# A change to a kernel

A Trainium2 kernel in raw Bass. Each change is traced through the code before it is run; then its result is given, and at the end why.

## The inputs

From the reference program:

~~~python
D_MODEL = 1024
BATCH = 1
SEQ = 256
DEPTH = 1
D_FF = 2816
F_GROUPS = 4
F_GROUP_CH = 128
F_WIDTH = F_GROUPS * F_GROUP_CH
DA_HEADS = 4
DA_HEAD_DIM = 64
DA_V_DIM = 2 * DA_HEAD_DIM
QK_WIDTH = DA_HEADS * 2 * DA_HEAD_DIM
V_WIDTH = DA_HEADS * DA_V_DIM
GATE_WIDTH = 2 * D_MODEL
IN_WIDTH = F_WIDTH + 2 * QK_WIDTH + V_WIDTH + GATE_WIDTH
REL_BUCKETS = 32
REL_MAX_DIST = 128
Q_BLOCK = 128
NORM_EPS = 1e-6
SUBLN_EPS = 1e-5
DEPTH_2 = 2
CHUNK = 64
N_A_LAYERS = DEPTH_2 // 2
N_B_LAYERS = DEPTH_2 - N_A_LAYERS
A_WIDTH = 2 * D_MODEL
A_GROUP_LEN = 128
A_HEAD_CH = 128
A_HEADS = A_WIDTH // A_HEAD_CH
B_HEAD_DIM = 64
B_HEADS = D_MODEL // B_HEAD_DIM
B_WIDTH = B_HEADS * B_HEAD_DIM
B_PREV_CHUNKS = 8
B_BAND = (B_PREV_CHUNKS + 1) * CHUNK
B_LEFT_PAD = B_PREV_CHUNKS * CHUNK
REL_CLIP = 256
N_REL = 2 * REL_CLIP + 1
EPS = 1e-6
NEG_INF = -1e30
_drawn_inputs = setup_inputs
def setup_inputs(seed=0):
    out = dict(first_inputs(seed))
    for name, value in second_inputs(seed + 1).items():
        if name != "x":
            out[name + "_2"] = value
    return out
def setup_inputs(seed=0):
    import zlib
    import numpy as np
    out = dict(_drawn_inputs(seed))
    spreads = {}
    factors = {'ffn1_norm': 4.879,
     'mix_norm': 2.947,
     'lambda_k1': 8.0,
     'lambda_q2': 8.0,
     'subln_g': 7.006,
     'ffn2_norm': 6.946,
     'a_norm_g_2': 3.753,
     'a_ln_g_2': 8.0,
     'a_ln_b_2': 8.0,
     'kv_norm_g_2': 8.0,
     'b_norm_g_2': 8.0,
     'final_norm_g_2': 2.843}
    for name, (base, spread) in spreads.items():
        noise = np.random.default_rng([zlib.crc32(name.encode()), seed]).standard_normal(out[name].shape)
        drawn = base * np.exp(spread * noise) if base else spread * noise
        out[name] = __import__('jax').numpy.asarray(drawn.astype(out[name].dtype))
    for name, factor in factors.items():
        out[name] = (out[name] * factor).astype(out[name].dtype)
    return out
~~~

## The kernel

This version passes the check below. Parts that the changes do not touch are left out, as marked.

~~~python
from contextlib import ExitStack
import numpy as np
import concourse.bass as bass
from concourse import mybir
from concourse.alu_op_type import AluOpType as ALU
P = 128
TOK = 256
NT = TOK // P
D = 1024
KD = D // P
BC = 256
FF = 2816
NF = FF // BC
HEADS1, VDIM1, DH = 4, 128, 64
HEADS2 = 16
AW = 2048
CHUNK = 64
# ... lines 18 to 21 left out
BUCKETS = list(range(15, -1, -1)) + list(range(17, 32))
STEPS = [1 - n for n in N_FROM[::-1]] + N_FROM
NSTEP = len(STEPS)
# ... lines 25 to 43 left out
NTH = {b: n for n, b in enumerate(BLOCKS)}
NB = len(BLOCKS)
NRAW, NHL = 4, 4
LEAD = 3
LANDED, _of_slot = [], [0] * NRAW
for _n, _b in enumerate(BLOCKS):
    _of_slot[_n % NRAW] += 32 if _b[1] == "yab" else 16
# ... lines 51 to 61 stand in the diff
GAINS = ["ffn1_norm", "mix_norm", "ffn2_norm", "final_norm", "a_norm_g_2", "kv_norm_g_2", "b_norm_g_2",
         "final_norm_g_2"]
def rows_done(g, t, half=1):
    return 2 * UNITS.index((g, t)) + half + 1
def squares_done(g, t):
    return 2 * [u for u in UNITS if u[0] != 6].index((g, t)) + 2
SEMS = {
# ... lines 69 to 72 left out
    "ident": "identity (2 steps)", "half": "the exponent -1/2",
    "acc_end": "banks of ACC that TensorE has ended (3 a phase; the last one counts in used)",
    "res": "half rows of X that took ACC", "ssq": "half rows squared", "var": "variances for GpSimd",
# ... lines 76 to 82 stand in the diff
    "bias_dve": "VectorE's sums (3 heads a step)", "bias_acc": "GpSimd's additions for head 3",
    "bias_out": "heads 0 and 1 -> SBUF",
    "lam": "VectorE's steps of lambda", "lam_act": "exponentials of lambda",
    "m_q": "Q -> SBUF", "m_k": "K -> SBUF", "m_v": "V -> SBUF", "m_uf": "Fourier input -> SBUF",
    "m_s": "score banks", "m_add": "bias added", "m_max": "row maxima", "m_neg": "negated maxima",
    "m_exp": "exponentials", "m_rcp": "1 / row sums", "m_c2": "lambda / row sum", "m_t2": "second softmax scaled",
    "m_attn": "attention rows", "m_pT_ps": "attention transposed", "m_pT": "and in SBUF", "m_pv": "attention * V",
    "m_on": "o -> SBUF", "m_sq": "o squared", "m_ssq": "sums of o squared", "m_onn": "o normalised (4 a step)",
# ... lines 91 to 100 stand in the diff
    "b_pT_ps": "probabilities transposed (3)", "b_pTa": "banks G, U of them in SBUF (2)", "b_pTb": "bank R",
    "b_pv": "probabilities * V", "b_oz": "o / row sum (2)", "b_sz": "silu(z)", "b_ozz": "o * silu(z)",
    "b_ozT": "and transposed",
}
def build(nc, T, out):
    f32, f32r, i32 = mybir.dt.float32, mybir.dt.float32r, mybir.dt.int32
    ACT, AX = mybir.ActivationFunctionType, mybir.AxisListType
    ctx = ExitStack()
    with ctx:
        KB = 1024
        cursor = [-(-nc.sbuf_base // 64) * 64]
        def at(name, cols, dt, offset):
            return nc.alloc_sbuf_tensor_at(name, [P, cols], dt, offset=offset)
# ... lines 114 to 122 left out
        X = sb("residual", NT * D)
        XN = sb("xn", NT * D)
        xn1 = cursor[0] - 4 * D
        HH_LAST, HL_LAST = at("h_hi_last", 512, f32r, xn1), at("h_lo_last", 512, f32r, xn1 + 2 * KB)
        XT = [sb("xT_hi", KD * TOK, f32r), sb("xT_lo", KD * TOK, f32r)]
        GAIN = [sb("gain0", D), sb("gain1", D)]
        SA, SB, H = sb("stage_a", 512), sb("stage_b", 512), sb("h", 512)
        HH, HL = sb("h_hi", 512, f32r), sb("h_lo", 512, f32r)
        OSQ = at("o_squared", 512, f32, cursor[0] - 2 * KB)
        IDENT = sb("ident", P)
        ST = sb("stats", 112)
        HALF = sb("minus_half", 4)
        r0 = region(16 * KB)
        XK = [at("xTk_hi", KD * TOK, f32r, r0), at("xTk_lo", KD * TOK, f32r, r0 + 8 * KB)]
        FT = [at("fourierT_hi", 4 * TOK, f32r, r0), at("fourierT_lo", 4 * TOK, f32r, r0 + 4 * KB)]
        OT = [at("attnT_hi", 4 * TOK, f32r, r0 + 8 * KB), at("attnT_lo", 4 * TOK, f32r, r0 + 12 * KB)]
        VG = at("v_gelu", NT * AW, f32, r0)
        a0 = region(44 * KB)
# ... lines 141 to 152 left out
        SGN = [at(f"bias_sign{b}", 512, f32, r0 + b * 2 * KB) for b in range(4)]
        BASE = at("bias_base", HEADS1, f32, a0 + 43 * KB + 512)
# ... lines 155 to 172 stand in the diff
            return ap.rearrange("p (a c) -> p a c", a=a)
        def fbc(ap, n):
# ... lines 175 to 204 left out
        def hi(act, n):
            if n < NB:
                act.wait_ge(full[n % NRAW], LANDED[n])
                if n >= NHL:
                    act.wait_ge(S["used"], n - NHL + 1)
                act.activation(HI[n % NHL][:, :], RAW[n % NRAW][:, :], ACT.Copy).then_inc(S["hi"], 1)
        def lo(dve, n):
            if n < NB:
                dve.wait_ge(S["hi"], n + 1)
                dve.tensor_tensor(LO[n % NHL][:, :], RAW[n % NRAW][:, :], HI[n % NHL][:, :].bitcast(f32),
                                  ALU.subtract).then_inc(S["lo"], 1)
        def lo_half(dve, n, half):
            if half == 0:
                dve.wait_ge(S["hi"], n + 1)
            c = slice(half * KD * BC // 2, (half + 1) * KD * BC // 2)
            op = dve.tensor_tensor(LO[n % NHL][:, c], RAW[n % NRAW][:, c], HI[n % NHL][:, c].bitcast(f32), ALU.subtract)
            if half:
                op.then_inc(S["lo"], 1)
# ... lines 223 to 228 left out
        def to_features(pe, n, bank, x, k0=0, nk=KD, half_way=0):
# ... lines 230 to 241 left out
        def to_tokens(pe, n, bank, x, tiles=range(NT), half_way=0, ks=range(KD)):
# ... lines 243 to 257 left out
        def contract_part(pe, ph, i, t, halves=(0, 1)):
# ... lines 259 to 275 left out
        def contract_last(pe, ph, q=None):
# ... lines 277 to 289 left out
        def transposes(pe, q, t):
            g = q if q < 3 else q + 1
            for half in range(2):
                b = 2 * t + half
                pe.wait_ge(S["xn"], rows_done(g, t, half))
                for k in range(4):
                    c = t * D + (4 * half + k) * P
                    end = pe.transpose(xt_bank(q, b)[:, k * P:(k + 1) * P], XN[:, c:c + P], IDENT[:, :])
                end.then_inc(S["xt_ps"], 1)
        def pe_ffn(pe, ph, q, after=None):
# ... lines 300 to 433 left out
        def pe_gates(pe):
# ... lines 435 to 469 left out
            for i in range(2, 4):
# ... lines 471 to 473 left out
                if i == 2:
# ... lines 475 to 524 stand in the diff
            for bank, heads in ((G, (0, 2)), (U, (1, 3))):
# ... lines 526 to 530 left out
                end.then_inc(S["b_s"], 1)
            pe.wait_ge(S["hl"], H0["chunk"] + i)
# ... lines 533 to 562 left out
        def b_ozT(pe, i):
            pe.wait_ge(S["b_ozz"], i + 1)
            for r in range(2):
                for qt in range(NT):
                    end = pe.transpose(R[:, r * TOK + qt * P:r * TOK + (qt + 1) * P],
# ... lines 568 to 574 stand in the diff
                if i == 0:
                    pe.wait_ge(S["xt_lo"], 16 + 1)
                    to_tokens(pe, n, M, XK, (0,), half_way=16 + 2)
                    transposes(pe, 4, 1)
                    pe.wait_ge(S["xt_lo"], 16 + 3)
                    to_tokens(pe, n, M, XK, (1,), half_way=16 + 4).then_inc(S["used"], 1)
# ... lines 581 to 622 left out
        def half_row(t, c):
            return slice(t * D + c * 512, t * D + (c + 1) * 512)
        def square(act, g, t, c):
            act.activation(SA[:, :] if (t, c) == (1, 0) else XN[:, half_row(t, c)], X[:, half_row(t, c)], ACT.Square,
                           scale=D ** -0.5,
                           accum_out=ST[:, 4 * g + 2 * t + c:4 * g + 2 * t + c + 1]).then_inc(S["ssq"], 1)
        def variance(dve, g, t):
            dve.wait_ge(S["ssq"], squares_done(g, t))
            c = RS_COL["norm", g, t][0]
            k = 4 * g + 2 * t
            dve.tensor_scalar(ST[:, c:c + 1], ST[:, k:k + 1], ST[:, k + 1:k + 2], 1e-6, ALU.add,
                              ALU.add).then_inc(S["var"], 1)
# ... lines 635 to 637 left out
            pool.tensor_tensor(ST[:, c:c + w], ST[:, c:c + w], HALF[:, 0:w], ALU.pow).then_inc(S["rsqrt"], 1)
        def rows(dve, g, t, dst, rstd_of=None):
            what = ("norm", g if rstd_of is None else rstd_of, t)
            c = RS_COL[what][0]
            dve.wait_ge(S["rsqrt"], RS_ORDER.index(what) + 1)
            dve.wait_ge(S[f"gain{g % 2}"], 16 * (g // 2 + 1))
            for n in range(2):
                dve.scalar_tensor_tensor(out=dst[:, half_row(t, n)], in0=X[:, half_row(t, n)], scalar=ST[:, c:c + 1],
                                         in1=GAIN[g % 2][:, n * 512:(n + 1) * 512], op0=ALU.mult,
                                         op1=ALU.mult).then_inc(S["xn"], 1)
        def add_acc(dve, t, c, scale):
            dve.scalar_tensor_tensor(out=X[:, half_row(t, c)], in0=ACC[2 * t + c][:, :], scalar=scale,
                                     in1=X[:, half_row(t, c)], op0=ALU.mult, op1=ALU.add).then_inc(S["res"], 1)
# ... lines 651 to 653 left out
        def xt_hi(act, q, x, b):
            act.wait_ge(S["xt_ps"], 4 * q + b + 1)
            act.activation(xt_dst(x[0], b), v3(xt_bank(q, b)[:, :], 4), ACT.Copy).then_inc(S["xt_hi"], 1)
        def xt_lo(dve, q, x, b):
# ... lines 658 to 660 left out
        def h_hi(act, ph, i):
            if 0 < i < COUNT[ph] - 1:
                act.wait_ge(S["used"], NTH[ph, CONTRACT[ph], i - 1] + 1)
            if (ph, i) == ("ffn2", 0):
                act.wait_ge(S["hT"], 1)
                act.activation(HH[:, :], M[:, :], ACT.Copy).then_inc(S["hh"], 1)
                return
            act.wait_ge(S["h"], H0[ph] + i + 1)
            act.activation(h_parts(ph, i)[0][:, :], H[:, :], ACT.Copy).then_inc(S["hh"], 1)
        def act_norm(act, r, g, q=None, x=None):
            for t, c in ((0, 0), (0, 1), (1, 0), (1, 1)):
                if q is not None and (t, c) == (1, 0):
                    xt_hi(act, q, x, 0)
                act.wait_ge(S["res"], 4 * r + 2 * t + c + 1)
                square(act, g, t, c)
            if q is not None:
                for b in range(1, 4):
                    xt_hi(act, q, x, b)
        def act_turn(act, r, g, q, x, n):
            hi(act, n + 1)
            for t in range(NT):
                for c in range(2):
                    act.wait_ge(S["res"], 4 * r + 2 * t + c + 1)
                    square(act, g, t, c)
                hi(act, n + 2 + t)
                xt_hi(act, q, x, 2 * t)
                xt_hi(act, q, x, 2 * t + 1)
        def act_ffn(act, ph):
            for i in range(NF):
                n = NTH[ph, "gate", i]
                bias = ph == "ffn1"
# ... lines 692 to 708 left out
                if 0 < i < NF - 1:
                    h_hi(act, ph, i)
                    hi(act, n + 2 + LEAD)
# ... lines 712 to 719 stand in the diff
                act.wait_ge(S["m_neg"], 2 * j + b // 2 + 1)
                for s in range(2):
                    o = XN[:, b * 512 + s * TOK:b * 512 + (s + 1) * TOK]
                    act.activation(o, o, ACT.Exp, bias=ST[:, 80 + 2 * b + s:81 + 2 * b + s],
                                   accum_out=ST[:, 88 + 2 * b + s:89 + 2 * b + s]).then_inc(S["m_exp"], 1)
        def t1_act(act, n):
            act.wait_ge(S["m_t1_ps"], n)
            act.activation(SA[:, :], M[:, :], ACT.Copy).then_inc(S["m_t1a"], 1)
# ... lines 728 to 757 left out
        def act_mixin(act):
# ... lines 759 to 776 left out
            m_pT_act(act, 0)
# ... lines 778 to 783 stand in the diff
            n = NTH["gates", "ga", 0]
            def gate_a(i):
                act.wait_ge(S["used"], NTH["gates", "ga", i] + 1)
                act.wait_ge(S["h"], H0["gates"] + i)
                act.activation(SA[:, :], G[:, :], ACT.Sigmoid).then_inc(S["silu"], 1)
# ... lines 789 to 818 left out
            hi(act, n + 15)
# ... lines 820 to 869 stand in the diff
            act.wait_ge(S["b_pT_ps"], 3 * i + 2)
            act.activation(PTB[:, 512:1024], U[:, :], ACT.Copy).then_inc(S["b_pTa"], 1)
        def h_hi_chunk(act, i):
            act.wait_ge(S["b_ozT"], i + 1)
            if 0 < i < 3:
                act.wait_ge(S["used"], NTH["chunk", "bout", i - 1] + 1)
            act.activation(h_parts("chunk", i)[0][:, :], R[:, :], ACT.Copy).then_inc(S["hh"], 1)
        def act_chunk(act):
            for i in range(4):
                n = NTH["chunk", "v", i]
                act.wait_ge(S["used"], n + 1)
# ... lines 881 to 887 stand in the diff
                else:
                    act.wait_ge(S["h"], H0["chunk"])
                act.activation(SB[:, :], G[:, :], ACT.Copy).then_inc(S["b_k"], 1)
                hi(act, n + 1 + LEAD)
                act.wait_ge(S["used"], n + 3)
                act.activation(GAIN[0][:, 0:512], U[:, :], ACT.Copy, scale=DH ** -0.5).then_inc(S["b_q"], 1)
                if i:
                    h_hi_chunk(act, i - 1)
                for c in range(8):
# ... lines 897 to 900 left out
                    act.activation(o, o, ACT.Exp, bias=ST[:, 80 + c:81 + c],
                                   accum_out=ST[:, 88 + c:89 + c]).then_inc(S["b_exp"], 1)
# ... lines 903 to 915 left out
        def h_lo(dve, ph, i):
            dve.wait_ge(S["hh"], H0[ph] + i + 1)
            a, b = h_parts(ph, i)
            src = M if (ph, i) == ("ffn2", 0) else H
            dve.tensor_tensor(b[:, :], src[:, :], a[:, :].bitcast(f32), ALU.subtract).then_inc(S["hl"], 1)
        def dve_turn(dve, r, g, q, ph, scale, x, n):
# ... lines 922 to 941 left out
        def dve_residual(dve, r, g, ph, scale, dst):
# ... lines 943 to 953 left out
        def dve_norm1(dve, q, g, x):
            xt_lo(dve, q, x, 0)
            variance(dve, g, 1)
            xt_lo(dve, q, x, 1)
            rows(dve, g, 1, XN)
            xt_lo(dve, q, x, 2)
            xt_lo(dve, q, x, 3)
# ... lines 961 to 1023 left out
        def bias_out(act):
            act.wait_ge(S["bias_dve"], 3 * NSTEP)
            for h, bank in enumerate((M, R)):
                act.activation(B1_OF[:, :, h, :], v3(bank[:, :], NT), ACT.Copy).then_inc(S["bias_out"], 1)
# ... lines 1028 to 1139 left out
            dve.tensor_scalar(r, r, 1.0 / VDIM1, 1e-5, ALU.mult, ALU.add).then_inc(S["var"], 1)
# ... lines 1141 to 1166 left out
        def dve_gates(dve):
            n = NTH["gates", "ga", 0]
            def gated(i):
                dve.wait_ge(S["yab_f"], i + 1)
                dve.wait_ge(S["silu"], H0["gates"] + i + 1)
                dve.tensor_tensor(SA[:, :], M[:, :], SA[:, :], ALU.mult).then_inc(S["gated_f"], 1)
                dve.wait_ge(S["used"], NTH["gates", "yab", i] + 1)
                dve.wait_ge(S["act_b"], i + 1)
                dve.tensor_tensor(SB[:, :], R[:, :], SB[:, :], ALU.mult).then_inc(S["gated_o"], 1)
                dve.wait_ge(S["gated_f"], i + 1)
                dve.wait_ge(S["gated_o"], i + 1)
                dve.wait_ge(S["hl"], H0["gates"] + i)
                dve.tensor_tensor(H[:, :], SA[:, :], SB[:, :], ALU.add).then_inc(S["h"], 1)
# ... lines 1180 to 1199 left out
            for c in range(14, 17):
                lo(dve, n + c)
# ... lines 1202 to 1268 stand in the diff
            hb = HB[:, i * 4 * TOK:(i + 1) * 4 * TOK].rearrange("p (h k) -> p h k", h=4)
            for n, bank in enumerate((G, U)):
                dve.wait_ge(S["b_s"], 4 * i + n + 1)
                dve.tensor_tensor(v3(XN[:, 0:D], 4)[:, n::2, ::-1], v3(bank[:, :], 2)[:, :, ::-1], hb[:, n::2, :],
                                  ALU.add).then_inc(S["b_add"], 1)
            dve.wait_ge(S["b_add"], 3 * i + 2)
            dve.tensor_reduce(ST[:, 80:84], v3(XN[:, 0:D], 4), AX.X, ALU.max).then_inc(S["b_max"], 1)
# ... lines 1276 to 1284 left out
        def b_oz_dve(dve, i):
# ... lines 1286 to 1292 left out
            dve.tensor_tensor(H[:, :], H[:, :], SA[:, :], ALU.mult).then_inc(S["b_ozz"], 1)
        def b_hl_dve(dve, i):
            dve.wait_ge(S["hh"], H0["chunk"] + i + 1)
            a, b = h_parts("chunk", i)
            dve.tensor_tensor(b[:, :], R[:, :], a[:, :].bitcast(f32), ALU.subtract).then_inc(S["hl"], 1)
        def b_pT_dve(dve, i):
            dve.wait_ge(S["b_pT_ps"], 3 * i + 3)
# ... lines 1300 to 1319 stand in the diff
                else:
                    dve.wait_ge(S["b_hb"], 16)
                    dve.memset(v3(HB[:, :], HEADS2)[0:CHUNK, :, 0:CHUNK], NEG).then_inc(S["b_mask"], 1)
# ... lines 1323 to 1325 left out
                dve.reciprocal(ST[:, 88:96], ST[:, 88:96]).then_inc(S["b_rcp"], 1)
# ... lines 1327 to 1336 left out
        def pool_bias(pool):
            for s in range(1, NSTEP):
                pool.wait_ge(S["bias_prod"], s + 1)
                pool.wait_ge(S["lo"], AFTER_LO[s])
                if s > 1:
# ... lines 1342 to 1348 stand in the diff
        block = ctx.enter_context(nc.Block())
        @block.sync
        def _(sp):
            for t in range(NT):
                sp.dma_start(X[:, t * D:(t + 1) * D], T["x"][0, t * P:(t + 1) * P, :]).then_inc(S[f"x_in{t}"], 16)
# ... lines 1354 to 1357 left out
            for m, name in enumerate(("lambda_q1", "lambda_k1", "lambda_q2", "lambda_k2")):
                sp.dma_start(LQ[:, m * DH:(m + 1) * DH], T[name][0].partition_broadcast(P)).then_inc(S["const_in"], 16)
            sp.dma_start(SUBG[:, :], T["subln_g"][0].partition_broadcast(P)).then_inc(S["const_in"], 16)
            sp.dma_start(CC[:, :], T["dft_ch"]).then_inc(S["const_in"], 16)
            sp.dma_start(CS[:, :].rearrange("p (t c k) -> p t c k", t=NT, c=2), T["dft_tok"]).then_inc(S["const_in"], 16)
            for n in range(LEAD, NB):
                b = BLOCKS[n - LEAD]
                if b == ("gates", "ga", 0):
# ... lines 1366 to 1372 stand in the diff
                    load_gain(sp, 6)
                load_block(sp, n)
            load_gain(sp, 7)
            rows_out = out[0].rearrange("(t p) (n c) -> t n p c", p=P, n=2)
            for t in range(NT):
                for n in range(2):
                    sp.wait_ge(S["xn"], rows_done(7, t, n))
# ... lines 1380 to 1382 left out
        def _(pool):
            pool.memset(IDENT[:, :], 0.0).then_inc(S["ident"], 1)
            pool.memset(HALF[:, :], -0.5).then_inc(S["half"], 1)
            pool.wait_ge(S["ident"], 1)
            pool.affine_select(out=IDENT[:, :], in_=IDENT[:, :], compare_op=ALU.not_equal, fill=1.0, base=0,
                               pattern=[[-1, P]], channel_multiplier=1).then_inc(S["ident"], 1)
            pool.wait_ge(S["half"], 1)
# ... lines 1390 to 1414 stand in the diff
            src = bass.AP(T["b_rel_bias_2"].tensor, P + 1, [[1, P], [NREL2, HEADS2], [1, TOK]])
            pool.dma_start(v3(HB[:, :], HEADS2), src).then_inc(S["b_hb"], 16)
# ... lines 1417 to 1419 left out
        def _(act):
# ... lines 1421 to 1440 left out
            act_turn(act, 0, 1, 1, XT, NTH["mixin", "v", 0])
            act_mixin(act)
# ... lines 1443 to 1452 stand in the diff
            act_norm(act, 4, 7)
        @block.vector
        def _(dve):
# ... lines 1456 to 1466 left out
            dve_ffn(dve, "ffn1")
# ... lines 1468 to 1473 stand in the diff
            variance(dve, 7, 1)
            rows(dve, 7, 1, XN)
        @block.tensor
        def _(pe):
            pe.wait_ge(S["ident"], 2)
# ... lines 1479 to 1485 stand in the diff
    import concourse.bacc as bacc
# ... lines 1487 to 1495 left out
    parts = [arrays.pop(name).reshape(AW // BC, BC) for name in ("a_ln_g_2", "a_ln_b_2", "a_b_s_2")]
    arrays["a_par"] = np.concatenate(parts, axis=1)
    nc = bacc.Bacc("TRN2", target_bir_lowering=False, num_devices=1)
    T = {name: nc.dram_tensor("in_" + name, a.shape, mybir.dt.from_np(a.dtype), kind="ExternalInput").ap()
# ... lines 1500 to 1504 left out
~~~

## The check

Each version is built for the chip and then run in the instruction-level simulator with its race detector on. The run must end, and the outputs must be finite and agree with the reference within bounds. A version can fail by a data race, a semaphore race, a deadlock, NaN or inf, wrong values, a read of memory that it has not written, or a refusal by the build. The simulator fills memory that was never written with NaN and refuses most reads of bytes that still belong to an earlier tile. The race detector takes semaphore waits and drains, with what follows from them, as order. Queue order serves between TensorE's matmuls and transposes, except in the row-tile case below; on another engine it does not order a compute instruction's write after an earlier compute instruction's read, whatever the distance. It also counts as data races, when nothing orders them, two engines on one PSUM bank and 32-partition quadrant, reads included; two matmuls from different row tiles of one tiling mode into one bank and quadrant; and two Pool instructions in which different Q7 cores both read or both write the same 16 partitions, the cores being counted from each operand's start partition. A wait on an engine's compute instruction covers its earlier compute instructions. Most reads of SBUF or PSUM bytes last written under another tensor's name are refused, padding included.

## Change 1, to the kernel above

~~~diff
--- before.py
+++ after.py
@@ -51,11 +51,11 @@
     LANDED.append(_of_slot[_n % NRAW])
 H0 = {"ffn1": 0, "gates": 11, "ffn2": 15, "gmlp": 26, "chunk": 34}
 ACT_B0 = {"gates": 0, "gmlp": 4}
-UNITS = [(0, 0), (0, 1), (1, 0), (1, 1), (2, 0), (2, 1), (3, 0), (4, 0), (3, 1), (4, 1),
+UNITS = [(0, 0), (0, 1), (1, 0), (1, 1), (2, 0), (2, 1), (4, 0), (4, 1), (3, 0), (3, 1),
          (5, 0), (5, 1), (6, 0), (6, 1), (7, 0), (7, 1)]
 RS_COL = {("norm", g, t): (32 + 2 * g + t, 1) for g in (0, 1) for t in range(NT)}
 RS_COL |= {("head", 0): (74, 4), ("head", 1): (74, 4)}
-RS_COL |= {("norm", g, t): (32 + 2 * g + t, 1) for g, t in UNITS if g in (2, 3, 4)}
+RS_COL |= {("norm", 2, t): (36 + t, 1) for t in range(NT)} | {("pair", t): (38 + 2 * t, 2) for t in range(NT)}
 RS_COL |= {("ln",): (72, 2)}
 RS_COL |= {("norm", g, t): (32 + 2 * g + t, 1) for g in (5, 7) for t in range(NT)}
 RS_ORDER = list(RS_COL)
@@ -76,7 +76,7 @@
     "rsqrt": "powers by GpSimd", "xn": "half rows normalised", "xt_ps": "banks of transposed rows",
     "xt_hi": "their hi parts", "xt_lo": "their lo parts", "out_done": "output stored",
     "silu": "first gate (bank G) -> SA", "act_b": "second gate (bank U) -> SB", "h": "h in SBUF",
-    "hh": "hi part of h", "hl": "lo part of h", "hT": "h of token-major blocks transposed",
+    "warm": "tables loaded ahead", "hh": "hi part of h", "hl": "lo part of h", "hT": "h of token-major blocks transposed",
     "yab_f": "Fourier half of a yab block multiplied", "gated_f": "Fourier branch gated", "gated_o": "attention branch gated",
     "bias_pos": "positions, bucket table and steps loaded", "bias_rel": "steps of bias_prepare",
     "bias_sign": "ScalarE's signs of key - query - step", "bias_prod": "its products of them with head 3's rises",
@@ -91,10 +91,12 @@
     "m_oT": "o transposed", "m_oT_hi": "its hi part", "m_oT_lo": "its lo part",
     "m_t1_ps": "channel DFT", "m_t1a": "token tile 0 of it in SBUF", "m_t1b": "token tile 1",
     "m_ft_ps": "token DFT", "m_ft_hi": "its hi part", "m_ft_lo": "its lo part",
-    "a_v": "v after gelu", "a_mu": "steps of its mean", "a_sq": "sums of (v - mean)^2", "a_zero": "W_s^T masked part",
-    "a_par": "LayerNorm parameters loaded", "a_ws": "W_s loaded", "a_wt_ps": "W_s transposed",
-    "a_wt": "and in SBUF (2 parts)", "a_vn": "v normalised (2 tiles)", "a_vg": "times gain", "a_vs": "plus bias",
-    "a_mix": "tokens mixed", "a_zu": "b_s added (2 tiles)", "a_mx": "times silu(z)",
+    "a_xg": "half rows of X times the final norm's gain", "a_pair": "steps of the two norms' variances",
+    "a_v": "v after gelu", "a_bn": "its statistics by 256", "a_mv": "its mean and variance (a token tile each)",
+    "a_mu": "its negated mean", "a_zero": "W_s^T masked part",
+    "a_par0": "LayerNorm parameters loaded, even blocks", "a_par1": "odd blocks", "a_ws": "W_s loaded", "a_wt_ps": "W_s transposed",
+    "a_wt": "and in SBUF (2 parts)", "a_vg": "(v - mean) * gain (2 tiles)", "a_vs": "v after LayerNorm (2 tiles)",
+    "a_mix": "tokens mixed", "a_zu": "b_s added", "a_ss": "gelu(u) * silu(z)",
     "b_hb": "relative bias loaded", "b_mask": "chunk mask in it", "b_k": "K -> SBUF", "b_q": "Q -> SBUF",
     "b_v": "V -> SBUF", "b_s": "score banks (4 an iteration)", "b_add": "bias added (3)", "b_max": "row maxima (2)",
     "b_neg": "negated maxima (2)", "b_exp": "exponentials (8)", "b_rcp": "1 / row sums",
@@ -155,18 +157,17 @@
         STAB = at("step_table", NSTEP * 5, f32, a0 + 39 * KB)
         RBI = at("rel_bias", 32 * HEADS1, f32, a0 + 39 * KB + 704)
         POS = at("positions", 3 * TOK + 8, i32, a0 + 40 * KB + 256)
-        APAR = at("ln_slices", 3 * BC, f32, a0)
-        WS = at("ws", 2 * P, f32, a0 + 3 * KB)
-        WT = at("wsT", 2 * P, f32, a0 + 4 * KB)
-        VN = at("v_norm", 512, f32, a0 + 5 * KB)
-        VL = at("v_ln", 512, f32, a0 + 7 * KB)
-        MX = at("mixed", 512, f32, a0 + 9 * KB)
+        APAR = [at(f"ln_slices{b}", 3 * BC, f32, a0 + 3 * b * KB) for b in range(2)]
+        WS = at("ws", 2 * P, f32, a0 + 6 * KB)
+        WT = at("wsT", 2 * P, f32, a0 + 7 * KB)
+        VL = [at(f"v_ln{b}", 512, f32, a0 + 8 * KB + 2 * b * KB) for b in range(2)]
+        MX = at("mixed", 512, f32, a0 + 12 * KB)
+        BST = at("v_stats", NT * 8 * 6, f32, a0 + 14 * KB)
         HB = at("bias2", HEADS2 * TOK, f32, a0)
         PTB = at("probsT1", 4 * 2 * P, f32, a0 + 16 * KB)
         G, U, M, R = [ctx.enter_context(nc.psum_tensor(n, [P, 512], f32)) for n in ("pG", "pU", "pM", "pR")]
         ACC = [ctx.enter_context(nc.psum_tensor(f"pAcc{i}", [P, 512], f32)) for i in range(4)]
         XBANK, XBANK_M = (G, U, M, R), (G, U, R, ACC[0])
-        VSUM = ST[:, 96:112]
         S = {n: ctx.enter_context(nc.semaphore("s_" + n)) for n in SEMS}
         full = [ctx.enter_context(nc.semaphore(f"s_full{s}")) for s in range(NRAW)]
         def v3(ap, a):
@@ -475,50 +476,61 @@
                     contract(pe, "gates", 1)
             contract_last(pe, "gates", 2)
         def pe_gmlp(pe):
-            transposes(pe, 3, 0)
             n = NTH["vgate", "v", 0]
-            pe.wait_ge(S["lo"], n + 1)
-            pe.wait_ge(S["xt_lo"], 12 + 1)
-            to_tokens(pe, n, ACC[0], XT, (0,), half_way=12 + 2)
-            transposes(pe, 3, 1)
-            pe.wait_ge(S["lo"], n + 2)
-            to_tokens(pe, n + 1, ACC[1], XT, (0,))
+            for c in range(3):
+                pe.wait_ge(S["lo"], n + c + 1)
+                if c == 0:
+                    pe.wait_ge(S["xt_lo"], 12 + 1)
+                    to_tokens(pe, n, ACC[0], XT, (0,), half_way=12 + 2)
+                elif c == 1:
+                    to_tokens(pe, n + 1, ACC[1], XT, (0,))
+                else:
+                    pe.wait_ge(S["res"], 12)
+                    to_tokens(pe, n + 2, ACC[2], XT, (0,), ks=range(0, 4))
+                    transposes(pe, 3, 1)
+                    to_tokens(pe, n + 2, ACC[2], XT, (0,), ks=range(4, KD))
             pe.wait_ge(S["xt_lo"], 12 + 3)
-            to_tokens(pe, n, ACC[0], XT, (1,), half_way=12 + 4).then_inc(S["used"], 1)
-            for c in range(1, 8):
-                n = NTH["vgate", "v", c]
-                pe.wait_ge(S["lo"], n + 1)
+            for c in range(3):
+                to_tokens(pe, n + c, ACC[c], XT, (1,), half_way=0 if c else 12 + 4).then_inc(S["used"], 1)
+            for c in range(3, 8):
+                pe.wait_ge(S["lo"], n + c + 1)
                 if c >= 4:
                     pe.wait_ge(S["a_v"], 2 * (c - 4 + 1))
-                to_tokens(pe, n, ACC[c % 4], XT, (1,) if c == 1 else (0, 1)).then_inc(S["used"], 1)
-            for i in range(8):
-                n = NTH["gmlp", "z", i]
-                pe.wait_ge(S["lo"], n + 1)
-                pe.wait_ge(S["silu"], H0["gmlp"] + i)
-                to_features(pe, n, G, XT).then_inc(S["used"], 1)
+                to_tokens(pe, n + c, ACC[c % 4], XT).then_inc(S["used"], 1)
+            def w_s_transposed(i):
                 pe.wait_ge(S["a_ws"], 16 * (i + 1))
                 if i:
                     pe.wait_ge(S["a_wt"], 2 * i)
                 for h in range(2):
                     end = pe.transpose(R[:, h * P:(h + 1) * P], WS[:, h * P:(h + 1) * P], IDENT[:, :])
                 end.then_inc(S["a_wt_ps"], 1)
-                n = NTH["gmlp", "u", i]
-                pe.wait_ge(S["lo"], n + 1)
-                pe.wait_ge(S["act_b"], ACT_B0["gmlp"] + i)
-                to_features(pe, n, U, XT).then_inc(S["used"], 1)
-                pe.wait_ge(S["a_vs"], i + 1)
+            def mix(i):
+                pe.wait_ge(S["a_vs"], 2 * (i + 1))
                 pe.wait_ge(S["a_wt"], 2 * (i + 1))
                 if i:
-                    pe.wait_ge(S["a_mx"], i)
+                    pe.wait_ge(S["a_zu"], i)
                 for h in range(2):
                     for g in range(NT):
                         end = pe.matmul(M[:, h * TOK + g * P:h * TOK + (g + 1) * P],
-                                        VL[:, g * BC + h * P:g * BC + (h + 1) * P], WT[:, h * P:(h + 1) * P],
+                                        VL[i % 2][:, g * BC + h * P:g * BC + (h + 1) * P], WT[:, h * P:(h + 1) * P],
                                         start=True, stop=True)
                 end.then_inc(S["a_mix"], 1)
+            for i in range(8):
+                n = NTH["gmlp", "z", i]
+                pe.wait_ge(S["lo"], n + 1)
+                pe.wait_ge(S["silu"], H0["gmlp"] + i)
+                to_features(pe, n, G, XT).then_inc(S["used"], 1)
+                if i == 1:
+                    mix(0)
+                w_s_transposed(i)
+                pe.wait_ge(S["lo"], n + 2)
+                pe.wait_ge(S["act_b"], ACT_B0["gmlp"] + i)
+                to_features(pe, n + 1, U, XT).then_inc(S["used"], 1)
+                if i:
+                    mix(i)
                 if 0 < i < 7:
                     contract(pe, "gmlp", i - 1)
-            contract_last(pe, "gmlp")
+            contract_last(pe, "gmlp", 4)
         def b_scores(pe, i):
             pe.wait_ge(S["b_k"], i + 1)
             pe.wait_ge(S["b_q"], i + 1)
@@ -568,7 +580,6 @@
                                        H[:, qt * BC + r * P:qt * BC + (r + 1) * P], IDENT[:, :])
             end.then_inc(S["b_ozT"], 1)
         def pe_chunk(pe):
-            transposes(pe, 4, 0)
             for i in range(4):
                 n = NTH["chunk", "v", i]
                 pe.wait_ge(S["lo"], n + 1)
@@ -712,8 +723,8 @@
                     if bias:
                         bias_sign(act, step_at(i, 2))
                         bias_sign(act, step_at(i, 3))
-                if bias and i == NF - 2:
-                    bias_out(act)
+            if ph == "ffn1":
+                bias_out(act)
             h_hi(act, ph, NF - 1)
         def m_softmax_act(act, j):
             for b in range(4):
@@ -778,6 +789,7 @@
             ft_act(act, 0)
             hi(act, n + 10)
             m_softmax_act(act, 1)
+            warm(act, 0, ACT.Sigmoid)
             m_uf_act(act, 1)
             hi(act, n + 11)
         def act_gates(act):
@@ -820,50 +832,62 @@
             gate_b(3)
             hi(act, n + 16)
             h_hi(act, "gates", 3)
-        def act_gmlp(act):
-            for t, c in ((0, 0), (0, 1), (1, 0), (1, 1)):
+        def warm(act, n, func):
+            if n:
+                act.wait_ge(S["warm"], n)
+            act.activation(ST[:, 111:112], HALF[:, 0:1], func).then_inc(S["warm"], 1)
+        def act_pair(act, n):
+            hi(act, n + 1)
+            def square_to(m, src, k):
+                if m > 1:
+                    act.wait_ge(S["ssq"], 12 + m - 1)
+                act.activation((SA, SB)[m % 2][:, :], src, ACT.Square, scale=D ** -0.5,
+                               accum_out=ST[:, k:k + 1]).then_inc(S["ssq"], 1)
+            def square_x(m, t, c):
                 act.wait_ge(S["res"], 8 + 2 * t + c + 1)
-                square(act, 3, t, c)
-                if (t, c) == (1, 1):
-                    xt_hi(act, 3, XT, 0)
-                    xt_hi(act, 3, XT, 1)
-                if c:
-                    for half in range(2):
-                        act.wait_ge(S["xn"], rows_done(3, t, half))
-                        square(act, 4, t, half)
+                square_to(m, X[:, half_row(t, c)], 12 + 2 * t + c)
+            def square_xg(m, t, c):
+                act.wait_ge(S["a_xg"], 2 * t + c + 1)
+                square_to(m, XN[:, half_row(t, c)], 16 + 2 * t + c)
+            for c in range(2):
+                square_x(2 * c, 0, c)
+                square_xg(2 * c + 1, 0, c)
+            hi(act, n + 2)
+            xt_hi(act, 3, XT, 0)
+            xt_hi(act, 3, XT, 1)
+            square_x(4, 1, 0)
+            hi(act, n + 3)
+            square_x(5, 1, 1)
+            square_xg(6, 1, 0)
+            square_xg(7, 1, 1)
             xt_hi(act, 3, XT, 2)
             xt_hi(act, 3, XT, 3)
+        def act_gmlp(act):
             for c in range(8):
                 n = NTH["vgate", "v", c]
                 act.wait_ge(S["used"], n + 1)
                 for t in range(NT):
                     act.activation(VG[:, t * AW + c * BC:t * AW + (c + 1) * BC], ACC[c % 4][:, t * BC:(t + 1) * BC],
-                                   ACT.Gelu_apprx_tanh,
-                                   accum_out=VSUM[:, t * 8 + c:t * 8 + c + 1]).then_inc(S["a_v"], 1)
-                if c == 7:
-                    act.wait_ge(S["a_mu"], 2)
-                    for t in range(NT):
-                        if t:
-                            act.wait_ge(S["a_sq"], t)
-                        act.activation(XN[:, :], VG[:, t * AW:(t + 1) * AW], ACT.Square, bias=ST[:, 70 + t:71 + t],
-                                       accum_out=ST[:, 72 + t:73 + t]).then_inc(S["a_sq"], 1)
-                hi(act, n + LEAD)
+                                   ACT.Gelu_apprx_tanh).then_inc(S["a_v"], 1)
+                hi(act, n + 4)
             for i in range(8):
                 n = NTH["gmlp", "z", i]
+                if i > 1:
+                    hi(act, n + 3)
                 act.wait_ge(S["used"], n + 1)
                 act.wait_ge(S["h"], H0["gmlp"] + i)
                 act.activation(SA[:, :], G[:, :], ACT.Silu).then_inc(S["silu"], 1)
-                hi(act, n + LEAD)
+                warm(act, 1 + 2 * i, ACT.Gelu_apprx_tanh)
+                if i != 1:
+                    hi(act, n + 4)
                 act.wait_ge(S["used"], n + 2)
                 act.activation(SB[:, :], U[:, :], ACT.Gelu_apprx_tanh).then_inc(S["act_b"], 1)
-                if i in (0, 7):
-                    h_hi(act, "gmlp", i)
-                hi(act, n + 1 + LEAD)
-                if i:
-                    if i < 7:
-                        h_hi(act, "gmlp", i)
-                    hi(act, n + 2 + LEAD)
-            hi(act, NTH["gmlp", "aout", 7] + LEAD)
+                if i < 7:
+                    warm(act, 2 + 2 * i, ACT.Silu)
+                    hi(act, n + 5)
+                if i == 0:
+                    hi(act, n + 6)
+                h_hi(act, "gmlp", i)
         def b_pT_act(act, i):
             act.wait_ge(S["b_pT_ps"], 3 * i + 1)
             act.activation(PTB[:, 0:512], G[:, :], ACT.Copy).then_inc(S["b_pTa"], 1)
@@ -881,7 +905,8 @@
                 if i:
                     act.wait_ge(S["b_pv"], i)
                 act.activation(XN[:, 1536:2048], M[:, :], ACT.Copy).then_inc(S["b_v"], 1)
-                hi(act, n + LEAD)
+                if i:
+                    hi(act, n + LEAD)
                 act.wait_ge(S["used"], n + 2)
                 if i:
                     act.wait_ge(S["b_s"], 4 * i)
@@ -1202,67 +1227,138 @@
             gated(3)
             h_lo(dve, "gates", 3)
             dve_turn(dve, 1, 2, 2, "gates", 1.0, XT, n + 16)
-        def dve_gmlp(dve):
-            n = NTH["vgate", "v", 0]
-            dve_residual(dve, 2, 3, "ffn2", 0.5, X)
-            variance(dve, 3, 1)
+        def dve_pair(dve, n):
+            def times_gain(t, c):
+                dve.wait_ge(S["res"], 8 + 2 * t + c + 1)
+                dve.wait_ge(S["gain1"], 16 * 2)
+                dve.tensor_tensor(XN[:, half_row(t, c)], X[:, half_row(t, c)], GAIN[1][:, c * 512:(c + 1) * 512],
+                                  ALU.mult).then_inc(S["a_xg"], 1)
+            def variances(t):
+                v1, v2 = ST[:, 38 + 2 * t:39 + 2 * t], ST[:, 39 + 2 * t:40 + 2 * t]
+                x0, x1, g0, g1 = (ST[:, k + 2 * t:k + 2 * t + 1] for k in (12, 13, 16, 17))
+                dve.wait_ge(S["ssq"], 12 + 4 * t + 3)
+                dve.tensor_scalar(v1, x0, x1, 1e-6, ALU.add, ALU.add).then_inc(S["a_pair"], 1)
+                dve.wait_ge(S["a_pair"], 2 * t + 1)
+                dve.tensor_scalar(v2, v1, 1e-6, g0, ALU.mult, ALU.add).then_inc(S["a_pair"], 1)
+                dve.wait_ge(S["a_pair"], 2 * t + 2)
+                dve.wait_ge(S["ssq"], 12 + 4 * t + 4)
+                dve.tensor_scalar(v2, v2, g1, None, ALU.add).then_inc(S["var"], 1)
+            def both_norms(t):
+                dve.wait_ge(S["rsqrt"], RS_ORDER.index(("pair", t)) + 1)
+                dve.wait_ge(S["gain0"], 16 * 3)
+                for c in range(2):
+                    o = XN[:, half_row(t, c)]
+                    dve.scalar_tensor_tensor(out=o, in0=o, scalar=ST[:, 39 + 2 * t:40 + 2 * t],
+                                             in1=GAIN[0][:, c * 512:(c + 1) * 512], op0=ALU.mult,
+                                             op1=ALU.mult).then_inc(S["xn"], 1)
+            lo_half(dve, n + 1, 0)
+            for c in range(2):
+                dve.wait_ge(S["acc_end"], 6 + c + 1)
+                add_acc(dve, 0, c, 0.5)
+                times_gain(0, c)
+            lo_half(dve, n + 1, 1)
+            variances(0)
+            both_norms(0)
+            lo_half(dve, n + 2, 0)
+            dve.wait_ge(S["acc_end"], 6 + 3)
+            add_acc(dve, 1, 0, 0.5)
             xt_lo(dve, 3, XT, 0)
             xt_lo(dve, 3, XT, 1)
-            rows(dve, 3, 1, X)
-            lo(dve, n - 2 + LEAD)
-            variance(dve, 4, 1)
-            rows(dve, 4, 1, XN)
+            dve.wait_ge(S["used"], NTH["ffn2", "down", NF - 1] + 1)
+            add_acc(dve, 1, 1, 0.5)
+            times_gain(1, 0)
+            times_gain(1, 1)
+            lo_half(dve, n + 2, 1)
+            variances(1)
+            both_norms(1)
+            lo_half(dve, n + 3, 0)
             xt_lo(dve, 3, XT, 2)
             xt_lo(dve, 3, XT, 3)
-            lo(dve, n - 1 + LEAD)
-            for c in range(7):
-                lo(dve, n + c + LEAD)
-            dve.wait_ge(S["a_v"], 16)
-            mu, var = ST[:, 70:72], ST[:, 72:74]
-            dve.tensor_reduce(mu, v3(VSUM, 2), AX.X, ALU.add).then_inc(S["a_mu"], 1)
-            dve.wait_ge(S["a_mu"], 1)
-            dve.tensor_scalar(mu, mu, -1.0 / AW, None, ALU.mult).then_inc(S["a_mu"], 1)
-            dve.wait_ge(S["a_sq"], 2)
-            dve.tensor_scalar(var, var, 1.0 / AW, 1e-6, ALU.mult, ALU.add).then_inc(S["var"], 1)
-            dve.wait_ge(S["rsqrt"], RS_ORDER.index(("ln",)) + 1)
-            dve.memset(v3(WT[:, :], 2)[CHUNK:P, :, 0:CHUNK], 0.0).then_inc(S["a_zero"], 1)
-            lo(dve, n + 7 + LEAD)
-            for i in range(8):
-                n = NTH["gmlp", "z", i]
+            lo_half(dve, n + 3, 1)
+            for t in range(NT):
+                for c in range(2):
+                    o = X[:, half_row(t, c)]
+                    dve.scalar_tensor_tensor(out=o, in0=o, scalar=ST[:, 38 + 2 * t:39 + 2 * t],
+                                             in1=GAIN[1][:, c * 512:(c + 1) * 512], op0=ALU.mult,
+                                             op1=ALU.mult).then_inc(S["xn"], 1)
+        def dve_gmlp(dve):
+            b3 = v3(BST[:, :], NT * 8)
+            def v_stats(c):
+                for t in range(NT):
+                    dve.wait_ge(S["a_v"], 2 * c + t + 1)
+                    dve.bn_stats(b3[:, t * 8 + c, :], v3(VG[:, :], NT)[:, t, c * BC:(c + 1) * BC]).then_inc(S["a_bn"], 1)
+            def v_ln(i):
+                if i > 1:
+                    dve.wait_ge(S["a_mix"], i - 1)
+                dve.wait_ge(S[f"a_par{i % 2}"], 16 * (i // 2 + 1))
+                par, x = APAR[i % 2], VL[i % 2]
+                for t in range(NT):
+                    dve.scalar_tensor_tensor(out=x[:, t * BC:(t + 1) * BC], in0=v3(VG[:, :], NT)[:, t, i * BC:(i + 1) * BC],
+                                             scalar=ST[:, 70 + t:71 + t], in1=par[:, 0:BC], op0=ALU.add,
+                                             op1=ALU.mult).then_inc(S["a_vg"], 1)
+                if i == 0:
+                    dve.wait_ge(S["rsqrt"], RS_ORDER.index(("ln",)) + 1)
+                for t in range(NT):
+                    dve.wait_ge(S["a_vg"], 2 * i + t + 1)
+                    o = x[:, t * BC:(t + 1) * BC]
+                    dve.scalar_tensor_tensor(out=o, in0=o, scalar=ST[:, 72 + t:73 + t], in1=par[:, BC:2 * BC],
+                                             op0=ALU.mult, op1=ALU.add).then_inc(S["a_vs"], 1)
+            def w_s(i):
                 if i:
                     dve.wait_ge(S["a_mix"], i)
-                    dve.wait_ge(S["a_vg"], i)
-                for t in range(NT):
-                    dve.tensor_scalar(VN[:, t * BC:(t + 1) * BC], v3(VG[:, :], NT)[:, t, i * BC:(i + 1) * BC],
-                                      ST[:, 70 + t:71 + t], ST[:, 72 + t:73 + t], ALU.add,
-                                      ALU.mult).then_inc(S["a_vn"], 1)
                 dve.wait_ge(S["a_wt_ps"], i + 1)
                 r3, w3 = v3(R[:, 0:2 * P], 2), v3(WT[:, :], 2)
                 dve.tensor_copy(w3[0:CHUNK, :, :], r3[0:CHUNK, :, :]).then_inc(S["a_wt"], 1)
                 dve.tensor_copy(w3[CHUNK:P, :, CHUNK:P], r3[CHUNK:P, :, CHUNK:P]).then_inc(S["a_wt"], 1)
-                lo(dve, n + LEAD)
+            def gated(i):
+                dve.wait_ge(S["silu"], H0["gmlp"] + i + 1)
+                dve.wait_ge(S["act_b"], ACT_B0["gmlp"] + i + 1)
+                dve.tensor_tensor(SB[:, :], SB[:, :], SA[:, :], ALU.mult).then_inc(S["a_ss"], 1)
                 dve.wait_ge(S["a_mix"], i + 1)
-                dve.wait_ge(S["a_par"], 16 * (i + 1))
                 m4, x4 = (v[:, :].rearrange("p (h g t) -> p h g t", h=2, g=NT) for v in (M, MX))
-                for g in range(NT):
-                    dve.tensor_tensor(x4[:, :, g, :], m4[:, :, g, :], v3(APAR[:, 2 * BC:3 * BC], 2),
-                                      ALU.add).then_inc(S["a_zu"], 1)
-                dve.wait_ge(S["a_zu"], 2 * i + 2)
-                dve.wait_ge(S["silu"], H0["gmlp"] + i + 1)
-                dve.tensor_tensor(MX[:, :], MX[:, :], SA[:, :], ALU.mult).then_inc(S["a_mx"], 1)
-                dve.wait_ge(S["act_b"], ACT_B0["gmlp"] + i + 1)
-                dve.wait_ge(S["a_mx"], i + 1)
+                b_s = v3(APAR[i % 2][:, 2 * BC:3 * BC], 2).unsqueeze(2).broadcast_to([P, 2, NT, P])
+                dve.tensor_tensor(x4, m4, b_s, ALU.add).then_inc(S["a_zu"], 1)
+                dve.wait_ge(S["a_ss"], i + 1)
+                dve.wait_ge(S["a_zu"], i + 1)
                 dve.wait_ge(S["hl"], H0["gmlp"] + i)
                 dve.tensor_tensor(H[:, :], MX[:, :], SB[:, :], ALU.mult).then_inc(S["h"], 1)
-                if i in (0, 7):
+            n = NTH["vgate", "v", 0]
+            for c in range(7):
+                v_stats(c)
+                lo(dve, n + 4 + c)
+            v_stats(7)
+            dve.wait_ge(S["a_bn"], 16)
+            for t in range(NT):
+                dve.bn_aggr(ST[:, 96 + 2 * t:98 + 2 * t], BST[:, t * 48:(t + 1) * 48]).then_inc(S["a_mv"], 1)
+            dve.wait_ge(S["a_mv"], 2)
+            mv = v3(ST[:, 96:100], NT)
+            dve.tensor_scalar(ST[:, 72:74], mv[:, :, 1], 1e-6, None, ALU.add).then_inc(S["var"], 1)
+            dve.tensor_scalar(ST[:, 70:72], mv[:, :, 0], -1.0, None, ALU.mult).then_inc(S["a_mu"], 1)
+            dve.memset(v3(WT[:, :], 2)[CHUNK:P, :, 0:CHUNK], 0.0).then_inc(S["a_zero"], 1)
+            dve.wait_ge(S["a_mu"], 1)
+            v_ln(0)
+            lo(dve, n + 11)
+            w_s(0)
+            n = NTH["gmlp", "z", 0]
+            lo(dve, n + 4)
+            v_ln(1)
+            lo(dve, n + 5)
+            gated(0)
+            h_lo(dve, "gmlp", 0)
+            w_s(1)
+            lo(dve, n + 6)
+            for i in range(1, 8):
+                n = NTH["gmlp", "z", i]
+                gated(i)
+                if i < 7:
+                    v_ln(i + 1)
+                    lo(dve, n + 5)
                     h_lo(dve, "gmlp", i)
-                if i < 7:
-                    lo(dve, n + 1 + LEAD)
-                if 0 < i < 7:
+                    lo(dve, n + 6)
+                    w_s(i + 1)
+                    lo(dve, n + 7)
+                else:
                     h_lo(dve, "gmlp", i)
-                    lo(dve, n + 2 + LEAD)
-                elif i == 7:
-                    lo(dve, n + 1 + LEAD)
         def b_after_v(dve, i):
             if i:
                 dve.wait_ge(S["b_pT_ps"], 3 * i)
@@ -1300,20 +1396,17 @@
             dve.tensor_copy(GAIN[0][:, 512:1024], R[:, :]).then_inc(S["b_pTb"], 1)
         def dve_chunk(dve):
             n = NTH["chunk", "v", 0]
-            dve_residual(dve, 3, 5, "gmlp", 1.0, XN)
-            dve_norm1(dve, 4, 5, XK)
-            lo(dve, n - 2 + LEAD)
+            dve_turn(dve, 3, 5, 4, "gmlp", 1.0, XK, n)
             for t in range(NT):
                 dve.wait_ge(S["xt_ps"], 16 + 2 * t + 2)
                 rows(dve, 6, t, XN, rstd_of=5)
             for b in range(4):
                 xt_lo(dve, 5, XT, b)
-            lo(dve, n - 1 + LEAD)
             for i in range(4):
                 n = NTH["chunk", "v", i]
                 if i:
                     b_oz_dve(dve, i - 1)
-                lo(dve, n + LEAD)
+                    lo(dve, n + LEAD)
                 lo(dve, n + 1 + LEAD)
                 if i:
                     b_hl_dve(dve, i - 1)
@@ -1342,7 +1435,7 @@
                     pool.wait_ge(S["bias_acc"], s - 1)
                 pool.tensor_tensor(B1_OF[:, :, 3, :], B1_OF[:, :, 3, :], v3(PROD[s % 2], NT), ALU.add).then_inc(S["bias_acc"], 1)
         def load_ln_params(pool, i):
-            pool.dma_start(APAR[:, :], T["a_par"][i, :].partition_broadcast(P)).then_inc(S["a_par"], 16)
+            pool.dma_start(APAR[i % 2][:, :], T["a_par"][i, :].partition_broadcast(P)).then_inc(S[f"a_par{i % 2}"], 16)
         def load_w_s(pool, i):
             ws = T["a_w_s_2"][0].rearrange("(n h) t s -> t n h s", h=2)
             pool.dma_start(v3(WS[:, :], 2), ws[:, i, :, :]).then_inc(S["a_ws"], 16)
@@ -1366,7 +1459,7 @@
                     load_gain(sp, 2)
                 elif b == ("ffn2", "gate", 0):
                     load_gain(sp, 3)
-                elif b == ("vgate", "v", 0):
+                elif b == ("ffn2", "gate", 1):
                     load_gain(sp, 4)
                 elif b == ("gmlp", "z", 0):
                     load_gain(sp, 5)
@@ -1390,25 +1483,19 @@
             power(pool, ("norm", 0, 0))
             power(pool, ("norm", 0, 1))
             pool_bias(pool)
-            for what in RS_ORDER[2:RS_ORDER.index(("norm", 4, 1)) + 1]:
+            for what in RS_ORDER[2:RS_ORDER.index(("pair", 1)) + 1]:
                 power(pool, what)
             pool.wait_ge(S["res"], 12)
             load_ln_params(pool, 0)
+            load_ln_params(pool, 1)
             load_w_s(pool, 0)
             power(pool, ("ln",))
-            for i in range(8):
-                pool.wait_ge(S["a_vn"], 2 * i + 2)
-                pool.wait_ge(S["a_par"], 16 * (i + 1))
-                g = APAR[:, 0:BC].unsqueeze(1).broadcast_to([P, NT, BC])
-                b = APAR[:, BC:2 * BC].unsqueeze(1).broadcast_to([P, NT, BC])
-                pool.tensor_tensor(v3(VL[:, :], NT), v3(VN[:, :], NT), g, ALU.mult).then_inc(S["a_vg"], 1)
-                pool.wait_ge(S["a_vg"], i + 1)
-                pool.tensor_tensor(v3(VL[:, :], NT), v3(VL[:, :], NT), b, ALU.add).then_inc(S["a_vs"], 1)
-                if i < 7:
-                    pool.wait_ge(S["a_wt_ps"], i + 1)
-                    load_w_s(pool, i + 1)
-                    pool.wait_ge(S["a_mx"], i + 1)
-                    load_ln_params(pool, i + 1)
+            for i in range(7):
+                pool.wait_ge(S["a_wt_ps"], i + 1)
+                load_w_s(pool, i + 1)
+                if i < 6:
+                    pool.wait_ge(S["a_zu"], i + 1)
+                    load_ln_params(pool, i + 2)
             power(pool, ("norm", 5, 0))
             power(pool, ("norm", 5, 1))
             pool.wait_ge(S["res"], 16)
@@ -1443,10 +1530,9 @@
             act_gates(act)
             act_turn(act, 1, 2, 2, XT, NTH["ffn2", "gate", 0])
             act_ffn(act, "ffn2")
-            hi(act, NTH["vgate", "v", 1])
-            hi(act, NTH["vgate", "v", 2])
+            act_pair(act, NTH["vgate", "v", 0])
             act_gmlp(act)
-            act_norm(act, 3, 5, 4, XK)
+            act_turn(act, 3, 5, 4, XK, NTH["chunk", "v", 0])
             for b in range(4):
                 xt_hi(act, 5, XT, b)
             act_chunk(act)
@@ -1468,6 +1554,7 @@
             dve_mixin(dve)
             dve_gates(dve)
             dve_ffn(dve, "ffn2")
+            dve_pair(dve, NTH["vgate", "v", 0])
             dve_gmlp(dve)
             dve_chunk(dve)
             dve_residual(dve, 4, 7, "chunk", 1.0, XN)
@@ -1479,7 +1566,7 @@
             pe_ffn(pe, "ffn1", 0, 1)
             pe_mixin(pe)
             pe_gates(pe)
-            pe_ffn(pe, "ffn2", 2)
+            pe_ffn(pe, "ffn2", 2, 3)
             pe_gmlp(pe)
             pe_chunk(pe)
 def kernel(**inputs):
~~~

### Trace

1. Hunks in order.
   - UNITS puts group 4 before group 3; RS_COL gets `("pair", t)` at ST columns 38+2t, width 2.
   - SEMS gains warm, a_xg, a_pair, a_bn, a_mv, a_par0/1 and a_ss.
   - APAR and VL are doubled, MX moves, BST is new, VSUM goes.
   - pe_gmlp: vgate tiles reordered, mix and w_s_transposed rearranged, `contract_last(pe, "gmlp", 4)`.
   - pe_chunk loses `transposes(pe, 4, 0)`; bias_out moves behind the ffn1 loop.
   - ScalarE: warm, act_pair, act_gmlp, one `hi` skipped in act_chunk.
   - VectorE: dve_pair, dve_gmlp, dve_turn in dve_chunk.
   - SP loads gain 4 earlier; in the gmlp part GpSimd keeps only powers and loads; the drivers follow.

2. Counts of xn. Indices 6 and 7 are (4,0), (4,1), so rows_done gives 13..16; (3,0), (3,1) give 17..20; (5,0) starts at 21. dve_pair increments both_norms(0), both_norms(1), then four halves of X, in that order. `transposes(pe, 3, …)` uses g=4 and waits 13..16. It closes.

3. Counts of ssq. Before the pair there are 12. Squares m=0..3 are X00, XG00, X01, XG01; `12 + 4 * t + 3` = 15 covers columns 12, 13, 16, and 16 covers 17. For t=1 the order is X10, X11, XG10, XG11: 19 covers 14, 15, 18, and 20 covers 19. Group 5 then needs 22. Scratch SA/SB: m waits ssq 12+m-1, so m-2 is complete.

4. Algebra. v1 = mean(x²)+eps; v2 = 1e-6·v1 + mean((xg)²). Two norms in series give r3·r4 = (v1·(mean((xg)²)/v1+eps))^-½ = v2^-½. XN = x·gain1·gain0·v2^-½ and X = x·gain1·v1^-½: right. Each read of v1/v2 in `variances` has an a_pair wait; the Trainium skill's Vector page says DRAIN does not make such a same-engine read-after-write safe, so these waits matter, and they are present.

5. Does times_gain(1, c) overwrite HH_LAST/HL_LAST? They lie on XN columns 1024..2047, tile 1. `dve.wait_ge(S["used"], NTH["ffn2", "down", NF - 1] + 1)` stands before it. Tile 0 is outside. In-place both_norms follows rsqrt, hence ssq, so the squares have read XN. Old transposes of XN were seen through xt_lo of q=2.

6. hi indices. With n = v0: act_pair gives n+1, n+2, n+3; vgate gives n+4..n+11. With z = n+8, i=0 gives z+4, z+5, z+6; i=1 (block z+2) gives z+7; i=2 (z+5) gives z+8, z+9, z+10; i=6 (z+17) gives 20, 21, 22; i=7 (z+20) gives 23, 24. act_turn from z+24 gives 25, 26, 27; act_chunk i=0 skips 27 and takes 28. No gap or repeat.
   lo: n+1..n+3, then n+4..n+10, n+11, z+4, z+5, z+6, then 7, 8, 9 for i=1 up to 22, 23, 24 for i=6. dve_turn is called, as in dve_gates, with its block's lo done; its body is left out.

7. Can hi(z+6) at i=0 stall ScalarE before h_hi(0)? It needs used for z+2, which is z-block 1. TensorE reaches it after u0, needing silu 0 and lo(z+2); both come first. Then `mix(0)` needs a_vs 2 and a_wt 2. gated(0) follows, then h_hi(0). w_s(1) needs a_mix 1 and a_wt_ps 2, reached after mix(0). mix(1) needs a_wt 4 and a_zu 1. No cycle.
   Middle, i=2: hi(z+8) needs aout 0 used, which contract(0) at TensorE i=1 supplies. w_s(2) needs the transpose after z-block 2, which waits silu of i=1 only. h_hi(2) needs aout 1, contracted at i=2 with hl(1), issued before w_s(2). Last, i=7: v_ln(7) ran at i=6, and its parameters need a_zu 6. Closed.

8. vgate banks. ACC[0] and ACC[1] are free through xn of (4,0), issued after res 10. ACC[2] has `pe.wait_ge(S["res"], 12)`. For c=2 the ks range is split around transposes(3, 1), with start and stop inside lines left out; the verdict cannot use them. ACC[3] follows the same wait. c≥4 waits a_v 2, 4, …. Starting tile 1 clears has_written of tile 0's quadrants, but tile 0 has finished, and the PSUM page of the Trainium skill says bits are cleared, not data.

9. Double buffers. VL[i%2] waits a_mix i-1, so mix(i-2) has read it. Parameters for i+2 are loaded after a_zu i+1, whose instruction reads the last third; v_ln(i) preceded it. The parity semaphores reach 16·(i//2+1), one load in flight each. WS is reloaded after a_wt_ps. BST holds 96 floats, 16 groups of 6, all written before a_bn 16, and two aggregations take 48 each. Its end is a0+14.375 KB; MX ends at a0+14 KB. HB overlays all of it after res 16.

10. LayerNorm. Variance and mean come from a_mv; -mean goes to ST 70/71, a_mu waited; (v+(-mean))·gain, then ·rstd + bias, with a_vg and rsqrt waited. The value equals the old one.

11. gated. SB is multiplied in place after act_b and silu; ScalarE rewrites SA/SB only after h of that i. `b_s` is [P,2,2,128] with a zero step on g: three free dimensions, which the scalar-operand page's three 3-D patterns for this instruction allow if partitions are counted apart. The element steps there are separate from partitions on the SBUF page. M is rewritten after a_zu i. H waits a_ss, a_zu and hl.

12. bias_out later. Could VectorE's sums stand behind ScalarE's later work? The old position already required 3·NSTEP before ScalarE's last silu, so they precede VectorE's use of it. R is rewritten by transposes after xn and M by the mixin's first v block after xt_lo, and both follow hh of the last step; that hh stands behind bias_out. Closed.

13. warm. Counts run 1 in the mixin, then waits 1, 2, 3, …, 15 at i=7. HALF is written before any rsqrt. Column 111 is the last of 112. Whether mixin code left out keeps a value at 111 is not visible; printed uses end at 95 there.

14. The gmlp/chunk turn. Square (1,0) goes to SA, (1,1) to XN after res, when the last contraction is used. XK over VG is written after v_ln(7) is long read. transposes(4, 0) writes G and U after xn 21, later than silu and gelu of i=7. Gain 4 needs gain0 48 and replaces gain 2, whose rows precede ffn2's gate 1. Gain 5 replaces gain 3 once z0 is reached, after xn 20 through `load_gain`'s unprinted wait.

15. Weighing. Every printed count, alias and wait closes. The riskiest new access is times_gain(1, c) over HL_LAST, closed by the wait on used of the last down block; next is the split ks and column 111, both in unseen lines. The forecast is a pass.

Verdict before the run: it passes the check (chance of passing: 80 in 100).

### Result

The version passed the check. It also gave the right result on a Trainium2 chip.

## Why change 1 passed

A near version failed with a semaphore race:

~~~text
SemaphoreRace: DVE (I-2647) waits for semaphore $175 s_a_par >= 16, which can be met by Pool (I-581) (incremented it to 16) and also by Pool (I-582) (incremented it to 32): on hardware the wait may pass after either.
~~~

From that version to this one:

~~~diff
--- before.py
+++ after.py
@@ -95,5 +95,5 @@
     "a_v": "v after gelu", "a_bn": "its statistics by 256", "a_mv": "its mean and variance (a token tile each)",
     "a_mu": "its negated mean", "a_zero": "W_s^T masked part",
-    "a_par": "LayerNorm parameters loaded", "a_ws": "W_s loaded", "a_wt_ps": "W_s transposed",
+    "a_par0": "LayerNorm parameters loaded, even blocks", "a_par1": "odd blocks", "a_ws": "W_s loaded", "a_wt_ps": "W_s transposed",
     "a_wt": "and in SBUF (2 parts)", "a_vg": "(v - mean) * gain (2 tiles)", "a_vs": "v after LayerNorm (2 tiles)",
     "a_mix": "tokens mixed", "a_zu": "b_s added", "a_ss": "gelu(u) * silu(z)",
@@ -1291,5 +1291,5 @@
                 if i > 1:
                     dve.wait_ge(S["a_mix"], i - 1)
-                dve.wait_ge(S["a_par"], 16 * (i + 1))
+                dve.wait_ge(S[f"a_par{i % 2}"], 16 * (i // 2 + 1))
                 par, x = APAR[i % 2], VL[i % 2]
                 for t in range(NT):
@@ -1436,5 +1436,5 @@
                 pool.tensor_tensor(B1_OF[:, :, 3, :], B1_OF[:, :, 3, :], v3(PROD[s % 2], NT), ALU.add).then_inc(S["bias_acc"], 1)
         def load_ln_params(pool, i):
-            pool.dma_start(APAR[i % 2][:, :], T["a_par"][i, :].partition_broadcast(P)).then_inc(S["a_par"], 16)
+            pool.dma_start(APAR[i % 2][:, :], T["a_par"][i, :].partition_broadcast(P)).then_inc(S[f"a_par{i % 2}"], 16)
         def load_w_s(pool, i):
             ws = T["a_w_s_2"][0].rearrange("(n h) t s -> t n h s", h=2)
~~~

The near version broke at the parameter prefetch. GpSimd now issues `load_ln_params(pool, 0)` and `load_ln_params(pool, 1)` with no wait between them, so two DMAs are in flight.

In the near version both increment `a_par`. The wait for block 0, `>= 16`, can then be met by either load. The message says this of the two Pool increments, to 16 and to 32. The Trainium skill's DMA page gives the same rule for hardware: the early engine completions of a second DMA can fill the first one's count, so each in-flight slot needs its own semaphore.

Here `S[f"a_par{i % 2}"], 16 * (i // 2 + 1)` gives each buffer its own count. `v_ln(0)` waits `a_par0` at 16 and `v_ln(1)` waits `a_par1` at 16. Load 2, the next on `a_par0`, is issued only after `a_zu` reaches 1. That increment comes from `gated(0)`, which follows `v_ln(0)` and its wait for load 0. Load 7, the last, waits for `a_zu` 6, behind block 5's wait on `a_par1`. So each semaphore has one load in flight. The `a_zu` wait also protects the buffer, because that addition is the last reader of block i's slices.

The trace in hindsight. The forecast was right. Step 9 decided it: "one load in flight each" holds for both parities through load 7, though it cites no rule for it. Step 7 is false in "which waits silu of i=1 only". With z as block `("gmlp", "z", 0)`, z-block 2 and its W_s transpose also wait for `lo` z+6, `a_ws` 48 and `a_wt` 4. These are all supplied earlier, so the absence of a cycle stands. Steps 6, 8, 13 and 14 rest partly on left-out lines: the body of `dve_turn`, the start/stop flags of the split `ks`, column 111 in the mixin, and `load_gain`'s wait. The passing run settles these for the simulator, and the right result on the chip agrees with it.

To carry over. When a change prefetches a second DMA before a wait that counts only the first one, and nothing orders it after the first one's completion, check that the two increment different semaphores. Where each load has a wait of its own, check also that each later load on a semaphore is issued only behind the wait for that semaphore's previous load, or is otherwise ordered after that load's completion.
